# A change to a kernel

A Trainium2 kernel in Tile for eight cores. Each change is traced through the code before it is run; then its result is given, and at the end why.

## The inputs

From the reference program:

~~~python
D_MODEL = 2048
BATCH = 1
SEQ = 256
DEPTH = 1
GRID_W = 64
N_MEM = 256
HEAD_DIM = 128
NA_HEADS = 8
NA_WIN_ROWS = 8
NA_WIN_COLS = 16
SG_GROUPS = 4
SG_CHUNK = 128
MEM_HEADS = 4
D_NA = NA_HEADS * HEAD_DIM
D_SG = SG_GROUPS * HEAD_DIM
D_MEM = MEM_HEADS * HEAD_DIM
D_MIX = D_NA + D_SG + D_MEM
D_IN = 3 * D_NA + 2 * D_SG + D_MEM
D_FF = 5632
EPS = 1e-6
NEG_INF = -1e30
kernel_name = "hybrid_natten_gmlp_memxattn_macaron"
_drawn_inputs = setup_float32
def setup_float32(seed: int = 0) -> dict:
    key = jax.random.key(0)
    ks = jax.random.split(key, 32)
    L = DEPTH
    def nrm(k, shape, scale):
        return jax.random.normal(k, shape, jnp.float32) * scale
    def gain(k, shape):
        return 1.0 + 0.05 * jax.random.normal(k, shape, jnp.float32)
    return {
        "x": nrm(ks[0], (BATCH, SEQ, D_MODEL), 1.0),
        "mem": nrm(ks[1], (BATCH, N_MEM, D_MODEL), 1.0),
        "ffn1_norm_pre": gain(ks[2], (L, D_MODEL)),
        "ffn1_w_gate_up": nrm(ks[3], (L, D_MODEL, 2 * D_FF), D_MODEL ** -0.5),
        "ffn1_w_down": nrm(ks[4], (L, D_FF, D_MODEL), D_FF ** -0.5),
        "ffn1_norm_post": gain(ks[5], (L, D_MODEL)),
        "mix_norm_pre": gain(ks[6], (L, D_MODEL)),
        "mem_norm": gain(ks[7], (L, D_MODEL)),
        "w_in": nrm(ks[8], (L, D_MODEL, D_IN), D_MODEL ** -0.5),
        "w_mem_kv": nrm(ks[9], (L, D_MODEL, 2 * D_MEM), D_MODEL ** -0.5),
        "na_rpb": nrm(ks[10], (L, NA_HEADS, 2 * NA_WIN_ROWS - 1, 2 * NA_WIN_COLS - 1), 0.1),
        "sg_ln_gain": gain(ks[11], (L, SG_GROUPS, HEAD_DIM)),
        "sg_ln_bias": nrm(ks[12], (L, SG_GROUPS, HEAD_DIM), 0.02),
        "sg_w_spatial": nrm(ks[13], (L, SG_GROUPS, SG_CHUNK, SG_CHUNK), SG_CHUNK ** -0.5),
        "sg_b_spatial": nrm(ks[14], (L, SG_GROUPS, SG_CHUNK), 0.02),
        "out_norm_na": gain(ks[15], (L, D_NA)),
        "out_norm_sg": gain(ks[16], (L, D_SG)),
        "out_norm_mem": gain(ks[17], (L, D_MEM)),
        "w_out": nrm(ks[18], (L, D_MIX, D_MODEL), D_MIX ** -0.5),
        "mix_norm_post": gain(ks[19], (L, D_MODEL)),
        "ffn2_norm_pre": gain(ks[20], (L, D_MODEL)),
        "ffn2_w_gate_up": nrm(ks[21], (L, D_MODEL, 2 * D_FF), D_MODEL ** -0.5),
        "ffn2_w_down": nrm(ks[22], (L, D_FF, D_MODEL), D_FF ** -0.5),
        "ffn2_norm_post": gain(ks[23], (L, D_MODEL)),
        "final_norm": gain(ks[24], (L, D_MODEL)),
    }
def setup_float32(seed=0):
    import zlib
    import numpy as np
    out = dict(_drawn_inputs(seed))
    spreads = {}
    factors = {'sg_ln_gain': 3.228,
     'sg_ln_bias': 8.0,
     'sg_b_spatial': 8.0,
     'out_norm_sg': 3.215,
     'out_norm_mem': 3.365,
     'ffn2_norm_post': 3.634}
    for name, (base, spread) in spreads.items():
        noise = np.random.default_rng([zlib.crc32(name.encode()), seed]).standard_normal(out[name].shape)
        drawn = base * np.exp(spread * noise) if base else spread * noise
        out[name] = __import__('jax').numpy.asarray(drawn.astype(out[name].dtype))
    for name, factor in factors.items():
        out[name] = (out[name] * factor).astype(out[name].dtype)
    return out
def setup_inputs():
    return {k: jnp.asarray(v).astype(jnp.bfloat16) for k, v in setup_float32(0).items()}
~~~

## The kernel

This version passes the check below. Parts that the changes do not touch are left out, as marked.

~~~python
from concourse import bass, mybir
BF = mybir.dt.bfloat16
F32 = mybir.dt.float32
A = mybir.AluOpType
AF = mybir.ActivationFunctionType
AX = mybir.AxisListType
ALL = [list(range(8))]
D = 2048
KT = 16
EPS = 1e-6
NEG = -1e30
SCALE = 128 ** -0.5
def input_shard_spec():
    return {}
class K:
    def __init__(self, tc, ins, out):
        self.tc, self.nc, self.ins, self.out = tc, tc.nc, ins, out
# ... lines 18 to 44 left out
    def load(self, us, out, in_):
        self.loads.append((us, out, in_))
    def pull(self, us, after=None):
        while self.loads and us > 0:
            t, o, i = self.loads.pop(0)
            us -= t
            d = self.nc.sync.dma_start(out=o, in_=i)
            if after is not None:
                self.tc.add_manual_dep(d.ins, after.ins.name, mybir.DependencyInfo(
                    mybir.DependencyClass.Sync, mybir.DependencyReason.DATA), reason="load behind exchange")
                after = None
    def pull_all(self, tile):
        n = max([i + 1 for i, (_, o, _) in enumerate(self.loads) if o.tensor is tile[:].tensor], default=0)
        self.pull(sum(l[0] for l in self.loads[:n]) - 0.01 if n else 0)
    def load_x(self):
        nc, cp, q = self.nc, self.cp, self.nc.sync
        self.rows = cp.tile([16, 128], BF, name="rows")
        self.xin = [self.xp.tile([128, D], BF, name="xin") for _ in range(2)]
        q.dma_start(out=self.xin[0][:, 0:1024], in_=self.ins["x"][0, 0:128, 0:1024])
        q.dma_start(out=self.xin[0][:, 1024:2048], in_=self.ins["x"][0, 0:128, 1024:2048])
        q.dma_start(out=self.rows[0:16, :], in_=self.ins["ffn1_norm_pre"][0].rearrange("(k f) -> k f", f=128))
        self.load_x1()
    def load_x1(self):
        self.nc.sync.dma_start(out=self.xin[1][:], in_=self.ins["x"][0, 128:256, :])
    def load_small1(self):
        nc, cp, ins, pid, grp = self.nc, self.cp, self.ins, self.pid, self.grp
        q = nc.sync
        self.rows2 = cp.tile([64, 128], BF, name="rows2")
        nc.gpsimd.memset(self.rows2[:], 0.0)
        q.dma_start(out=self.rows2[0:16, :], in_=ins["mem_norm"][0].rearrange("(k f) -> k f", f=128))
        q.dma_start(out=self.rows2[32:33, :], in_=ins["out_norm_na"][0:1, bass.ds(pid * 128, 128)])
        q.dma_start(out=self.rows2[33:34, :], in_=ins["out_norm_sg"][0:1, bass.ds(grp * 128, 128)])
        q.dma_start(out=self.rows2[34:35, :], in_=ins["out_norm_mem"][0:1, bass.ds(grp * 128, 128)])
        self.xres = []
        for hf in range(2):
            t = cp.tile([128, 256], BF, name=f"xres{hf}")
            q.dma_start(out=t[:], in_=ins["x"][0, bass.ds(pid * 16 + hf * 128, 16), :].rearrange("t (c f) -> t c f", f=256))
            self.xres.append(t)
        self.g = {}
        self.load_gain("ffn1_norm_post")
        self.load_gain("mix_norm_pre")
# ... lines 86 to 103 stand in the diff
            t = cp.tile([128, 4, 64], BF, name=f"bmr{hf}")
# ... lines 105 to 111 stand in the diff
    def col_gains(self, rows, name):
        nc = self.nc
        n = rows.shape[0]
        ps = self.ptp.tile([128, n], BF, name="tp")
        nc.tensor.transpose(ps[:], rows[:], self.ident[0:n, 0:n])
        t = self.cp.tile([128, n], F32, name=name)
        nc.vector.tensor_copy(t[:], ps[:])
        return t
    def prep_late(self):
        nc, cp = self.nc, self.cp
        ps = self.ptp.tile([128, 128], BF, name="tp")
        nc.tensor.transpose(ps[:], self.wsr[:], self.ident[:])
        self.wsT = cp.tile([128, 128], BF, name="wsT")
        nc.scalar.copy(self.wsT[:], ps[:])
        self.bm = []
        for hf in range(2):
            psb = self.ptp.tile([128, 256], F32, name="tp")
            nc.tensor.matmul(psb[:], self.flip[:], self.bmr[hf][:].rearrange("p a b -> p (a b)"), start=True, stop=True)
            t = cp.tile([128, 4, 64], F32, name=f"bm{hf}")
            nc.scalar.copy(t[:].rearrange("p a b -> p (a b)"), psb[:])
            for rr in range(2):
                v = t[rr * 64:(rr + 1) * 64]
                nc.gpsimd.affine_select(out=v[:, :, 16:64], in_=v[:, :, 16:64], compare_op=A.is_gt, fill=NEG,
                                        base=8 - 16, pattern=[[0, 4], [-1, 48]], channel_multiplier=1)
                nc.gpsimd.affine_select(out=v[:, :, 0:48], in_=v[:, :, 0:48], compare_op=A.is_ge, fill=NEG,
                                        base=8, pattern=[[0, 4], [1, 48]], channel_multiplier=-1)
            self.bm.append(t)
    def rsqrt(self, dst, src, n=1):
        self.nc.gpsimd.tensor_tensor(out=dst, in0=src, in1=self.mhalf[:, 0:n], op=A.pow)
    def transpose_x(self, hf, xT, gcol):
        nc = self.nc
        x = self.xin[hf]
        for k4 in range(4):
            ps = self.pacc.tile([128, 4, 128], BF, name="acc")
# ... lines 146 to 169 left out
        ps = self.ptp.tile([128, 128], F32, name="tp")
# ... lines 171 to 186 left out
    def gu(self, wgu, xk, rbc, hT, hf):
        nc = self.nc
        bank = [self.pacc.tile([128, 4, 128], F32, name="acc") for _ in range(3)]
# ... lines 190 to 192 left out
        def mm(k, n):
# ... lines 194 to 208 left out
        t = self.sm.tile([128, 6, 128], F32, name="gt")
        t2 = self.sm.tile([128, 5, 128], F32, name="gt2")
        s = self.sm.tile([128, 6, 128], F32, name="gs")
        def scale(o, i, n):
# ... lines 213 to 222 left out
    def down(self, wd, hT, hf, sems):
        nc, cc = self.nc, self.cc
        wv = wd[:].rearrange("p j (c i f) -> p j i c f", c=8, i=2)
        recv = self.recv[hf]
        for i in range(2):
            part = self.bp.tile([128, 8, 128], BF, name="part", bufs=3)
            for q in range(2):
                ps = self.pacc.tile([128, 512], F32, name="acc")
                for j in range(6):
                    lo = 0 if j < 5 else 64
# ... lines 233 to 242 left out
                if q == 1:
                    inc = cc.remote_dma_broadcast_einops(recv[:, :, i, :], part[:], remote_sem=sems[i],
                                                         rearrange="R (S p) c f -> S (p c) R f")
                    cc.wait_inc(sems[i], inc, acquire=[recv[:, :, i, :]])
# ... lines 247 to 249 left out
        ps = self.ptp.tile([128, 1], F32, name="tp")
        for n, c in enumerate(cols):
            nc.tensor.matmul(ps[:], self.bd[:].rearrange("p a b -> p (a b)"), c, start=(n == 0), stop=(n == len(cols) - 1))
        t = self.sm.tile([128, 2], F32, name="rr", bufs=4)
# ... lines 254 to 260 left out
    def chain(self, src, gpost, gnext, hres, hresg, w, sems, dst, rdst, keep, final):
        nc, cc = self.nc, self.cc
        ss = self.sm.tile([128, 4], F32, name="css", bufs=2)
        fg = self.sm.tile([128, 256], F32, name="fg", bufs=2)
        kind, f = src
        for i in range(2):
            sl = slice(i * 128, i * 128 + 128)
            if kind == "sum":
                ps = self.pacc.tile([128, 128], F32, name="acc")
# ... lines 270 to 272 left out
            else:
                fi = f[:, sl]
            junk = self.sm.tile([128, 256], BF, name="junkc", bufs=2)
            nc.scalar.activation(junk[:, sl], fi, AF.Square, accum_out=ss[:, i:i + 1])
            nc.vector.tensor_tensor(out=fg[:, sl], in0=fi, in1=gpost[:, sl], op=A.mult)
        yield
        fgp = self.sm.tile([128, 256], F32, name="fgp", bufs=2)
        nc.vector.tensor_tensor(out=fgp[:], in0=fg[:], in1=gnext[:], op=A.mult)
        r = self.row_r([ss[:, 0:1], ss[:, 1:2]], w)
        h = self.cp.tile([128, 256], F32, name=keep, bufs=2)
        if final:
            hg = self.sm.tile([128, 256], F32, name="s", bufs=2)
        else:
            hg = self.sm.tile([128, 256], BF, name="hg", bufs=2)
        if not final:
            nc.vector.scalar_tensor_tensor(out=hg[:], in0=fgp[:], scalar=r, in1=hresg[:], op0=A.mult, op1=A.add)
        nc.vector.scalar_tensor_tensor(out=h[:], in0=fg[:], scalar=r, in1=hres[:], op0=A.mult, op1=A.add)
        if final:
            nc.vector.scalar_tensor_tensor(out=hg[:], in0=fgp[:], scalar=r, in1=hresg[:], op0=A.mult, op1=A.add)
        junk = self.sm.tile([128, 256], BF, name="junkc", bufs=2)
        yield
        if final:
            nc.scalar.activation(junk[:], h[:], AF.Square, accum_out=ss[:, 2:3])
            r2 = self.row_r([ss[:, 2:3]], 1.0)
            o = self.bp.tile([128, 256], BF, name="fin", bufs=2)
            nc.vector.tensor_scalar(out=o[:], in0=hg[:], scalar1=r2, scalar2=None, op0=A.mult)
            inc = cc.remote_dma_broadcast_einops(dst[:], o[:], remote_sem=sems[0], repeat="R p f -> S p R f")
            cc.wait_inc(sems[0], inc, acquire=[dst[:]])
            yield
            return
        snd = self.bp.tile([128, 16, 8, 2], BF, name="snd", bufs=2)
        for i in range(2):
            ps = self.ptp.tile([128, 16, 8], BF, name="tp")
            nc.tensor.transpose(ps[:].rearrange("p t c -> p (t c)"), hg[:, i * 128:(i + 1) * 128], self.ident[:])
# ... lines 307 to 313 stand in the diff
        nc.scalar.activation(junk[:], h[:], AF.Square, accum_out=ss[:, 2:3])
        yield
        r2 = self.row_r([ss[:, 2:3]], 1.0)
        m16 = self.sm.tile([128, 16], F32, name="m16", bufs=2)
        nc.vector.tensor_scalar(out=m16[:], in0=self.bd16[:], scalar1=r2, scalar2=None, op0=A.mult)
        yield
# ... lines 320 to 326 stand in the diff
        yield
    def load_mixer(self, parts):
        nc, pid, grp = self.nc, self.pid, self.grp
        w = self.ins["w_in"][0].rearrange("(k p) f -> p k f", p=128)
        if 0 in parts:
            self.win = self.wp.tile([128, 6, 16, 128], BF, name="win")
        offs = (pid * 128, pid * 128 + 1024, pid * 128 + 2048, grp * 128 + 3072, grp * 128 + 3584, grp * 128 + 4096)
        for s in parts:
            for k in range(0, 16, 4):
                self.load(0.73, self.win[:, s, k:k + 4], w[:, k:k + 4, bass.ds(offs[s], 128)])
    def load_mem(self):
        nc, grp = self.nc, self.grp
        wk = self.ins["w_mem_kv"][0].rearrange("(k p) f -> p k f", p=128)
        self.memx = []
        for hf in range(2):
            t = self.xp.tile([128, D], BF, name="xin")
            self.load(1.57, t[:], self.ins["mem"][0, hf * 128:(hf + 1) * 128, :])
            self.memx.append(t)
    def load_wkv(self):
        nc, grp = self.nc, self.grp
        wk = self.ins["w_mem_kv"][0].rearrange("(k p) f -> p k f", p=128)
        self.wkv = self.wp.tile([128, 2, 16, 128], BF, name="wkv")
        for s, off in enumerate((grp * 128, grp * 128 + 512)):
            for k in range(0, 16, 4):
                self.load(0.73, self.wkv[:, s, k:k + 4], wk[:, k:k + 4, bass.ds(off, 128)])
    def load_wout(self):
        nc, pid = self.nc, self.pid
        w = self.ins["w_out"][0].rearrange("(k p) f -> p k f", p=128)
        self.wout = self.wp.tile([128, 16, 256], BF, name="wout")
        for k in range(0, 16, 8):
            self.load(1.57, self.wout[:, k:k + 8], w[:, k:k + 8, bass.ds(pid * 256, 256)])
    def mem_norm(self):
        for hf in range(2):
            r = self.tok_r(self.memx[hf])
            self.nc.vector.tensor_scalar(out=self.memx[hf][:], in0=self.memx[hf][:], scalar1=r, scalar2=None, op0=A.mult)
    def mem_T(self):
        nc = self.nc
        self.memT = self.bp.tile([128, 16, 256], BF, name="xT")
        for hf in range(2):
            x = self.memx[hf]
            for k4 in range(4):
                ps = self.ptp.tile([128, 4, 128], BF, name="tp")
                for kk in range(4):
# ... lines 370 to 376 stand in the diff
        memT = self.memT
        self.kmT = self.cp.tile([128, 256], BF, name="kmT")
        self.vm = self.cp.tile([128, 2, 128], BF, name="vm")
        ps = self.pacc.tile([128, 256], F32, name="acc")
        for k in range(16):
            nc.tensor.matmul(ps[:], self.wkv[:, 0, k, :], memT[:, k, :], start=(k == 0), stop=(k == 15))
            if k % 4 == 3:
                yield
        nc.scalar.copy(self.kmT[:], ps[:])
        ps = self.pacc.tile([128, 2, 128], F32, name="acc")
        for m in range(2):
            for k in range(16):
                nc.tensor.matmul(ps[:, m, :], memT[:, k, m * 128:(m + 1) * 128], self.wkv[:, 1, k, :],
                                 start=(k == 0), stop=(k == 15))
                if k % 8 == 7:
                    yield
        nc.scalar.copy(self.vm[:], ps[:])
    def proj_na(self, hf):
        nc = self.nc
        xk = self.xn1[:, hf].rearrange("p r (t k) -> p k (r t)", k=16)
        rb = self.rn1[:, hf].rearrange("p r t -> p (r t)")
        ps = self.pacc.tile([128, 2, 128], F32, name="acc")
        for s in range(2):
            for k in range(16):
                nc.tensor.matmul(ps[:, s, :], self.win[:, s, k, :], xk[:, k, :], start=(k == 0), stop=(k == 15))
                if k % 8 == 7:
                    yield
        nc.vector.tensor_tensor(out=self.qkv[:, 0:2, hf, :], in0=ps[:], in1=rb.unsqueeze(1).broadcast_to([128, 2, 128]), op=A.mult)
        ps = self.pacc.tile([128, 128], F32, name="acc")
        for k in range(16):
            nc.tensor.matmul(ps[:], xk[:, k, :], self.win[:, 2, k, :], start=(k == 0), stop=(k == 15))
            if k == 7:
                yield
        nc.scalar.copy(self.qkv[:, 2, hf, :], ps[:])
        yield
    def select_unit(self):
        nc = self.nc
        self.xsel = self.bp.tile([128, 16, 256], BF, name="xT")[:, 0:8].rearrange("p a b -> p (a b)")
        nc.vector.tensor_copy(self.xsel[:], self.xn1[:, bass.ds(self.half, 1)].rearrange("p o r f -> p (o r f)"))
        self.rsel = self.sm.tile([128, 128], F32, name="rsel")
        nc.vector.tensor_copy(self.rsel[:], self.rn1[:, bass.ds(self.half, 1)].rearrange("p o r t -> p (o r t)"))
        self.rcol = self.sm.tile([128, 1], F32, name="rcol")
        j = self.sm.tile([128, 128], F32, name="dg")
        nc.vector.tensor_tensor_reduce(out=j[:], in0=self.rsel[:], in1=self.ident[:], scale=1.0, scalar=0.0,
                                       op0=A.mult, op1=A.add, accum_out=self.rcol[:])
    def proj_unit(self):
        nc = self.nc
        xk = self.xsel.rearrange("p (r t k) -> p k (r t)", k=16, r=8)
        ps = self.pacc.tile([128, 128], F32, name="acc")
        for k in range(16):
            nc.tensor.matmul(ps[:], self.win[:, 5, k, :], xk[:, k, :], start=(k == 0), stop=(k == 15))
            if k == 7:
                yield
        self.qm = self.sm.tile([128, 128], BF, name="qm")
        nc.vector.tensor_tensor(out=self.qm[:], in0=ps[:], in1=self.rsel[:], op=A.mult)
        yield
        self.gs = self.sm.tile([128, 6, 128], F32, name="gs")
        self.uv = self.gs[:, 4:6].rearrange("p a b -> p (a b)")
        ps = self.pacc.tile([128, 128], F32, name="acc")
        for k in range(16):
            nc.tensor.matmul(ps[:], xk[:, k, :], self.win[:, 4, k, :], start=(k == 0), stop=(k == 15))
            if k == 7:
                yield
        nc.scalar.activation(self.uv[:, 128:256], ps[:], AF.Copy, scale=self.rcol[:])
        yield
        ps = self.pacc.tile([128, 128], F32, name="acc")
        for k in range(16):
            nc.tensor.matmul(ps[:], self.win[:, 3, k, :], xk[:, k, :], start=(k == 0), stop=(k == 15))
            if k == 7:
                yield
        nc.vector.tensor_tensor(out=self.uv[:, 0:128], in0=ps[:], in1=self.rsel[:], op=A.mult)
        yield
    def attn(self, slot):
        nc = self.nc
        ps = self.pacc.tile([128, 256], F32, name="acc")
        s = self.sm.tile([128, 256], F32, name="s", bufs=2)
        if slot < 2:
            nc.tensor.matmul(ps[:], self.qkv[:, 0, slot, :], self.qkv[:, 1].rearrange("p a b -> p (a b)"), start=True, stop=True)
            nc.vector.scalar_tensor_tensor(out=s[:], in0=ps[:], scalar=SCALE, in1=self.bm[slot][:].rearrange("p a b -> p (a b)"),
                                           op0=A.mult, op1=A.add)
            v, gcol, src = self.qkv[:, 2], 32, s
        else:
            nc.tensor.matmul(ps[:], self.qm[:], self.kmT[:], start=True, stop=True)
            v, gcol, src = self.vm[:], 34, ps
        st = self.sm.tile([128, 4], F32, name="st", bufs=2)
        nc.vector.tensor_reduce(out=st[:, 0:1], in_=src[:], axis=AX.X, op=A.max, negate=True)
        sc = 1.0
        if slot == 3:
            nc.vector.tensor_scalar(out=st[:, 0:1], in0=st[:, 0:1], scalar1=SCALE, scalar2=None, op0=A.mult)
            sc = SCALE
        p = self.sm.tile([128, 256], BF, name="p", bufs=2)
        nc.scalar.activation(p[:], src[:], AF.Exp, bias=st[:, 0:1], scale=sc, accum_out=st[:, 1:2])
        nc.vector.reciprocal(st[:, 2:3], st[:, 1:2])
        pn = self.sm.tile([128, 256], BF, name="pn", bufs=2)
        if slot < 2:
            nc.vector.scalar_tensor_tensor(out=pn[:], in0=p[:], scalar=st[:, 2:3], in1=self.rn1[:].rearrange("p h r t -> p (h r t)"),
                                           op0=A.mult, op1=A.mult)
        else:
            nc.vector.tensor_scalar(out=pn[:], in0=p[:], scalar1=st[:, 2:3], scalar2=None, op0=A.mult)
        yield
        pst = self.ptp.tile([128, 2, 128], BF, name="tp")
        for m in range(2):
            nc.tensor.transpose(pst[:, m, :], pn[:, m * 128:(m + 1) * 128], self.ident[:])
        pT = self.sm.tile([128, 2, 128], BF, name="pT", bufs=2)
        nc.vector.tensor_copy(pT[:], pst[:])
        yield
        ps = self.pacc.tile([128, 128], F32, name="acc")
        for m in range(2):
            nc.tensor.matmul(ps[:], v[:, m, :], pT[:, m, :], start=(m == 0), stop=(m == 1))
        yield from self.emit_y(ps[:], gcol, slot)
    def emit_y(self, yT, gcol, slot):
        nc, cc = self.nc, self.cc
        self.evy = nc.vector.tensor_scalar(out=self.ysend[:, slot, :], in0=yT, scalar1=self.gcol2[:, gcol:gcol + 1], scalar2=None, op0=A.mult)
        sem = self.sem_y[slot]
        inc = cc.remote_dma_broadcast_einops(self.yall[:, :, slot, :], self.ysend[:, slot, :], remote_sem=sem,
                                             repeat="R p f -> S p R f")
        cc.wait_inc(sem, inc, acquire=[self.yall[:, :, slot, :]])
        sq = self.sm.tile([128, 128], BF, name="sq", bufs=2)
        nc.scalar.activation(sq[:], yT, AF.Square)
# ... lines 496 to 571 stand in the diff
    def run(self):
        nc, tc, ins, cc = self.nc, self.tc, self.ins, self.cc
        pid = nc.partition_id()
        self.pid = pid
        self.grp = pid // 2
        self.half = pid % 2
        with tc.manual_schedule():
            self.body()
    def body(self):
        nc, tc, ins, cc = self.nc, self.tc, self.ins, self.cc
        s = iter(cc.sems)
# ... lines 583 to 589 stand in the diff
        self.load_x()
        self.consts()
        wgu1 = self.load_gu(ins["ffn1_w_gate_up"], True)
        wd1 = self.load_wd(ins["ffn1_w_down"])
        self.pull(99)
        gcol = self.col_gains(self.rows, "gcol")
        xT = self.bp.tile([128, 16, 256], BF, name="xT")
        self.transpose_x(0, xT, gcol)
        self.transpose_x(1, xT, gcol)
        rx = self.cp.tile([128, 2, 128], F32, name="rx")
        hT = self.bp.tile([128, 6, 256], BF, name="hT")
        ga = self.gu(wgu1, lambda k: xT[:, k, 0:128], rx[:, 0], hT, 0)
        gb = self.gu(wgu1, lambda k: xT[:, k, 128:256], rx[:, 1], hT, 1)
        rr = [self.tok_r(self.xin[hf]) for hf in range(2)]
        for k in range(12):
            take(ga, 1)
            take(gb, 1)
# ... lines 607 to 614 stand in the diff
        self.load_wout()
        take(ga)
        take(gb)
        wgu2 = self.load_gu(ins["ffn2_w_gate_up"], False)
        nc.scalar.preload_act_table_set("exp_and_others")
        hres = self.xres
        hresg = [self.pre_res(hres[hf], self.g["mix_norm_pre"]) for hf in range(2)]
        def ch1(hf):
            return self.chain(("sum", self.recv[hf]), self.g["ffn1_norm_post"], self.g["mix_norm_pre"], hres[hf], hresg[hf], 0.5,
                              sem_c[hf], self.xn1[:, hf], self.rn1[:, hf], "h1", False)
        da, db, ca, cb = self.down(wd1, hT, 0, sem_d[0]), self.down(wd1, hT, 1, sem_d[1]), ch1(0), ch1(1)
# ... lines 626 to 635 stand in the diff
        self.pull(1.4, self.ev)
# ... lines 637 to 729 stand in the diff
            return self.chain(("sum", self.recv[hf]), self.g["ffn2_norm_post"], self.g["final_norm"], h2[hf], hresg[hf], 0.5,
# ... lines 731 to 743 stand in the diff
def take(gen, n=10 ** 9):
    for _ in range(n):
        if next(gen, gen) is gen:
            return
def kernel(tc, ins, outs):
    k = K(tc, ins, outs[0])
    with tc.sbuf_pool(name="cp", bufs=1) as k.cp, tc.sbuf_pool(name="wp", bufs=1) as k.wp, \
            tc.sbuf_pool(name="xp", bufs=2) as k.xp, tc.sbuf_pool(name="bp", bufs=1) as k.bp, \
            tc.sbuf_pool(name="sm", bufs=1) as k.sm, tc.sbuf_pool(name="rp", bufs=1) as rp, \
            tc.psum_pool(name="pacc", bufs=6) as k.pacc, tc.psum_pool(name="ptp", bufs=2) as k.ptp:
        k.recv = [rp.tile([128, 8, 2, 128], BF, name=f"recv{i}") for i in range(2)]
        k.xn1 = rp.tile([128, 2, 8, 256], BF, name="xn1")
        k.xn2 = [k.xn1[:, 0], k.xn1[:, 1]]
# ... lines 757 to 766 stand in the diff
~~~

## The check

Each version is built for the chip and then run in the instruction-level simulator with its race detector on. The run must end, and the outputs must be finite and agree with the reference within bounds. A version can fail by a data race, a semaphore race, a deadlock, NaN or inf, wrong values, a read of memory that it has not written, or a refusal by the build. The simulator fills memory that was never written with NaN and refuses most reads of bytes that still belong to an earlier tile. Tile gives a tile its slot at its first write; tiles of one tag take their slots in the order in which the code first writes them, while other ready work may be reordered; a deadlock over slots is found when the kernel is built. The race detector takes semaphore waits and drains, with what follows from them, as order. Queue order serves between TensorE's matmuls and transposes, except in the row-tile case below; on another engine it does not order a compute instruction's write after an earlier compute instruction's read, whatever the distance. It also counts as data races, when nothing orders them, two engines on one PSUM bank and 32-partition quadrant, reads included; two matmuls from different row tiles of one tiling mode into one bank and quadrant; and two Pool instructions in which different Q7 cores both read or both write the same 16 partitions, the cores being counted from each operand's start partition. A wait on an engine's compute instruction covers its earlier compute instructions. Most reads of SBUF or PSUM bytes last written under another tensor's name are refused, padding included.

## Change 1, to the kernel above

~~~diff
--- before.py
+++ after.py
@@ -86,18 +86,17 @@
     def load_gain(self, n):
         t = self.cp.tile([128, 256], BF, name="g_" + n)
         a = self.ins[n][0, 0:1]
-        self.nc.sync.dma_start(out=t[:], in_=bass.AP(a.tensor, 0, [[0, 16], [256, 8], [1, 256]]))
+        self.load(0.2, t[:], bass.AP(a.tensor, 0, [[0, 16], [256, 8], [1, 256]]))
         self.g[n] = t
     def load_small2(self):
         nc, cp, ins, pid, grp = self.nc, self.cp, self.ins, self.pid, self.grp
-        q = nc.sync
         self.lng = cp.tile([128, 128], BF, name="lng")
         self.lnb = cp.tile([128, 128], BF, name="lnb")
         self.bsb = cp.tile([128, 128], BF, name="bsb")
         self.wsr = cp.tile([128, 128], BF, name="wsr")
         for t, n in ((self.lng, "sg_ln_gain"), (self.lnb, "sg_ln_bias"), (self.bsb, "sg_b_spatial")):
-            q.dma_start(out=t[:], in_=ins[n][0, bass.ds(grp, 1), :].broadcast_to([128, 128]))
-        q.dma_start(out=self.wsr[:], in_=ins["sg_w_spatial"][0, bass.ds(grp, 1), :, :].rearrange("o p q -> (o p) q"))
+            self.load(0.18, t[:], ins[n][0, bass.ds(grp, 1), :].broadcast_to([128, 128]))
+        self.load(0.18, self.wsr[:], ins["sg_w_spatial"][0, bass.ds(grp, 1), :, :].rearrange("o p q -> (o p) q"))
         self.bmr = []
         a = ins["na_rpb"][0, bass.ds(pid, 1), 0:1, 0:1]
         for hf in range(2):
@@ -105,7 +104,7 @@
             for rr in range(2):
                 r = hf * 2 + rr
                 src = bass.AP(a.tensor, a.offset + ((7 - r) * 31 - 48), [[1, 64], [31, 4], [1, 64]])
-                q.dma_start(out=t[rr * 64:(rr + 1) * 64], in_=src)
+                self.load(0.18, t[rr * 64:(rr + 1) * 64], src)
             self.bmr.append(t)
         for n in ("mix_norm_post", "ffn2_norm_pre", "ffn2_norm_post", "final_norm"):
             self.load_gain(n)
@@ -307,7 +306,7 @@
             if i == 0:
                 nc.scalar.copy(snd[:, :, :, i], ps[:])
             else:
-                self.ev = nc.vector.tensor_copy(snd[:, :, :, i], ps[:])
+                nc.vector.tensor_copy(snd[:, :, :, i], ps[:])
         inc = cc.remote_dma_broadcast_einops(dst[:], snd[:].rearrange("p t c i -> p (t c i)"), remote_sem=sems[0],
                                              repeat="R p f -> S p R f")
         cc.wait_inc(sems[0], inc, acquire=[dst[:]])
@@ -320,7 +319,7 @@
         ps = self.ptp.tile([128, 16], F32, name="tp")
         nc.tensor.matmul(ps[:], self.ones128[:], m16[:], start=True, stop=True)
         r16 = self.bp.tile([128, 16], F32, name="r16", bufs=2)
-        nc.vector.tensor_copy(r16[:], ps[:])
+        self.ev = nc.vector.tensor_copy(r16[:], ps[:])
         inc = cc.remote_dma_broadcast_einops(rdst, r16[:], remote_sem=sems[1], repeat="R p f -> S p R f")
         cc.wait_inc(sems[1], inc, acquire=[rdst])
         self.hout = h
@@ -370,7 +369,12 @@
                     k = k4 * 4 + kk
                     nc.tensor.transpose(ps[:, kk, :], x[:, k * 128:(k + 1) * 128], self.ident[:])
                 o = self.memT[:, k4 * 4:k4 * 4 + 4, hf * 128:(hf + 1) * 128]
-                nc.vector.tensor_tensor(out=o, in0=ps[:], in1=self.gcol2[:, k4 * 4:k4 * 4 + 4].unsqueeze(2).broadcast_to([128, 4, 128]), op=A.mult)
+                if k4 % 2 == 0:
+                    nc.vector.tensor_tensor(out=o, in0=ps[:], in1=self.gcol2[:, k4 * 4:k4 * 4 + 4].unsqueeze(2).broadcast_to([128, 4, 128]), op=A.mult)
+                else:
+                    for kk in range(4):
+                        k = k4 * 4 + kk
+                        nc.scalar.activation(o[:, kk, :], ps[:, kk, :], AF.Copy, scale=self.gcol2[:, k:k + 1])
                 yield
     def mem_kv(self):
         nc = self.nc
@@ -496,76 +500,85 @@
         yield
         ps = self.ptp.tile([128, 1], F32, name="tp")
         nc.tensor.matmul(ps[:], sq[:], self.ones[:], start=True, stop=True)
-        nc.vector.tensor_copy(self.sst[:, slot:slot + 1], ps[:])
-        yield
-    def spatial(self):
-        nc = self.nc
-        x = self.uv
+        c = (0, 1, 3, 2)[slot]
+        nc.vector.tensor_copy(self.sst[:, c:c + 1], ps[:])
+        yield
+    def gelu2(self, o, x, n):
+        nc = self.nc
         c0 = (2 / 3.141592653589793) ** 0.5
-        tt = self.sm.tile([128, 6, 128], F32, name="gt")
-        a, b, c = [tt[:, 2 * n:2 * n + 2].rearrange("p a b -> p (a b)") for n in range(3)]
+        a, b, c, th = [self.gt[:, n, :] for n in range(4)]
         nc.scalar.activation(a, x, AF.Square)
         nc.vector.tensor_scalar(out=b, in0=a, scalar1=c0 * 0.044715, scalar2=c0, op0=A.mult, op1=A.add)
         nc.vector.tensor_tensor(out=c, in0=b, in1=x, op=A.mult)
-        th, y2 = [self.gs[:, 2 * n:2 * n + 2].rearrange("p a b -> p (a b)") for n in range(2)]
         nc.scalar.activation(th, c, AF.Tanh)
-        nc.vector.scalar_tensor_tensor(out=y2, in0=th, scalar=1.0, in1=x, op0=A.add, op1=A.mult)
+        nc.vector.scalar_tensor_tensor(out=o, in0=th, scalar=1.0, in1=x, op0=A.add, op1=A.mult)
+    def spatial_v(self):
+        nc = self.nc
+        self.gt = self.sm.tile([128, 6, 128], F32, name="gt")
+        y2 = self.gs[:, 2, :]
+        self.gelu2(y2, self.uv[:, 128:256], 0)
         bs = self.sm.tile([128, 6], F32, name="bs")
-        nc.vector.bn_stats(bs[:], y2[:, 128:256])
+        nc.vector.bn_stats(bs[:], y2)
         mv = self.sm.tile([128, 4], F32, name="mv")
         nc.vector.bn_aggr(mv[:, 0:2], bs[:])
         nc.vector.tensor_scalar(out=mv[:, 2:3], in0=mv[:, 1:2], scalar1=4 * EPS, scalar2=None, op0=A.add)
         self.rsqrt(mv[:, 3:4], mv[:, 2:3])
         v1 = self.sm.tile([128, 128], F32, name="v1")
-        nc.vector.tensor_scalar(out=v1[:], in0=y2[:, 128:256], scalar1=mv[:, 0:1], scalar2=mv[:, 3:4], op0=A.subtract, op1=A.mult)
+        nc.vector.tensor_scalar(out=v1[:], in0=y2, scalar1=mv[:, 0:1], scalar2=mv[:, 3:4], op0=A.subtract, op1=A.mult)
         v2 = self.sm.tile([128, 128], F32, name="v2")
         nc.vector.tensor_tensor(out=v2[:], in0=v1[:], in1=self.lng[:], op=A.mult)
-        vn = self.sm.tile([128, 128], BF, name="vn")
-        nc.vector.tensor_tensor(out=vn[:], in0=v2[:], in1=self.lnb[:], op=A.add)
-        yield
+        self.vn = self.sm.tile([128, 128], BF, name="vn")
+        nc.vector.tensor_tensor(out=self.vn[:], in0=v2[:], in1=self.lnb[:], op=A.add)
+    def spatial_u(self):
+        self.gelu2(self.gs[:, 3, :], self.uv[:, 0:128], 0)
+    def spatial(self):
+        nc = self.nc
         psm = self.pacc.tile([128, 128], F32, name="acc")
-        nc.tensor.matmul(psm[:], vn[:], self.wsT[:], start=True, stop=True)
+        nc.tensor.matmul(psm[:], self.vn[:], self.wsT[:], start=True, stop=True)
         mx = self.sm.tile([128, 128], F32, name="v1")
         nc.vector.tensor_tensor(out=mx[:], in0=psm[:], in1=self.bsb[:], op=A.add)
         ysg = self.sm.tile([128, 128], F32, name="v2")
-        nc.vector.scalar_tensor_tensor(out=ysg[:], in0=mx[:], scalar=0.5, in1=y2[:, 0:128], op0=A.mult, op1=A.mult)
+        nc.vector.scalar_tensor_tensor(out=ysg[:], in0=mx[:], scalar=0.5, in1=self.gs[:, 3, :], op0=A.mult, op1=A.mult)
         yield from self.emit_y(ysg[:], 33, 2)
-    def send_ss(self):
+    def send_ss(self, lo):
         nc, cc = self.nc, self.cc
-        inc = cc.remote_dma_broadcast_einops(self.ssall[:], self.sst[:], remote_sem=self.sem_ss, repeat="R p f -> S p R f")
-        cc.wait_inc(self.sem_ss, inc, acquire=[self.ssall[:]])
-    def branch_r(self, hf):
-        nc = self.nc
-        t = self.sm.tile([128, 8], F32, name=f"br{hf}")
-        v = self.ssall[:].rearrange("p (g n) s -> p s n g", n=2)
-        nc.vector.tensor_reduce(out=t[:, 0:1], in_=self.ssall[:, :, hf], axis=AX.X, op=A.add)
-        nc.vector.tensor_reduce(out=t[:, 1:3], in_=v[:, 2:4, hf, :], axis=AX.X, op=A.add)
-        nc.vector.tensor_scalar(out=t[:, 3:4], in0=t[:, 0:1], scalar1=1.0 / 1024, scalar2=EPS, op0=A.mult, op1=A.add)
-        nc.vector.tensor_scalar(out=t[:, 4:6], in0=t[:, 1:3], scalar1=1.0 / 512, scalar2=EPS, op0=A.mult, op1=A.add)
-        r = self.sm.tile([128, 3], F32, name=f"brr{hf}")
-        self.rsqrt(r[:], t[:, 3:6], 3)
-        return r
-    def out_half(self, hf, r, sem):
+        sl = slice(0, 3) if lo == 0 else slice(3, 4)
+        dst = self.ssall[lo > 0]
+        inc = cc.remote_dma_broadcast_einops(dst[:], self.sst[:, sl], remote_sem=self.sem_ss[lo > 0], repeat="R p f -> S p R f")
+        cc.wait_inc(self.sem_ss[lo > 0], inc, acquire=[dst[:]])
+    def branch_r(self):
+        nc = self.nc
+        t = self.sm.tile([128, 8], F32, name="br0")
+        nc.vector.tensor_reduce(out=t[:, 0:2], in_=self.ssall[0][:, :, 0:2].rearrange("p r s -> p s r"), axis=AX.X, op=A.add)
+        nc.vector.tensor_reduce(out=t[:, 2:4], in_=self.ssall[0][:, :, 2].rearrange("p (g n) -> p n g", n=2), axis=AX.X, op=A.add)
+        nc.vector.tensor_scalar(out=t[:, 4:6], in0=t[:, 0:2], scalar1=1.0 / 1024, scalar2=EPS, op0=A.mult, op1=A.add)
+        nc.vector.tensor_scalar(out=t[:, 6:8], in0=t[:, 2:4], scalar1=1.0 / 512, scalar2=EPS, op0=A.mult, op1=A.add)
+        self.rb = self.sm.tile([128, 4], F32, name="brr0")
+        self.rsqrt(self.rb[:], t[:, 4:8], 4)
+    def branch_r_sg(self):
+        nc = self.nc
+        t = self.sm.tile([128, 4], F32, name="br1")
+        nc.vector.tensor_reduce(out=t[:, 0:2], in_=self.ssall[1][:, :, 0].rearrange("p (g n) -> p n g", n=2), axis=AX.X, op=A.add)
+        nc.vector.tensor_scalar(out=t[:, 2:4], in0=t[:, 0:2], scalar1=1.0 / 512, scalar2=EPS, op0=A.mult, op1=A.add)
+        self.rs = self.sm.tile([128, 2], F32, name="brr1")
+        self.rsqrt(self.rs[:], t[:, 2:4], 2)
+    def out_mm(self, hf, slot):
+        nc = self.nc
+        ps = self.pacc.tile([128, 256], F32, name="acc")
+        if slot == 0:
+            for h in range(8):
+                nc.tensor.matmul(ps[:], self.yall[:, h, hf, :], self.wout[:, h, :], start=(h == 0), stop=(h == 7))
+        else:
+            for g in range(4):
+                nc.tensor.matmul(ps[:], self.yall[:, 2 * g + hf, slot, :], self.wout[:, 4 * slot + g, :], start=(g == 0), stop=(g == 3))
+        return ps
+    def out_send(self, hf, t1, ps, sem):
         nc, cc = self.nc, self.cc
-        ps0 = self.pacc.tile([128, 256], F32, name="acc")
-        ps1 = self.pacc.tile([128, 256], F32, name="acc")
-        ps2 = self.pacc.tile([128, 256], F32, name="acc")
-        for h in range(8):
-            nc.tensor.matmul(ps0[:], self.yall[:, h, hf, :], self.wout[:, h, :], start=(h == 0), stop=(h == 7))
-        for b in range(2):
-            o = ps1[:] if b == 0 else ps2[:]
-            for g in range(4):
-                nc.tensor.matmul(o, self.yall[:, 2 * g + hf, 2 + b, :], self.wout[:, 8 + 4 * b + g, :], start=(g == 0), stop=(g == 3))
-        t0 = self.sm.tile([128, 256], F32, name="s", bufs=2)
-        nc.scalar.activation(t0[:], ps0[:], AF.Copy, scale=r[:, 0:1])
-        t1 = self.sm.tile([128, 256], F32, name="s", bufs=2)
-        nc.vector.scalar_tensor_tensor(out=t1[:], in0=ps1[:], scalar=r[:, 1:2], in1=t0[:], op0=A.mult, op1=A.add)
-        o = self.bp.tile([128, 256], BF, name="osnd")
-        self.evo = nc.vector.scalar_tensor_tensor(out=o[:], in0=ps2[:], scalar=r[:, 2:3], in1=t1[:], op0=A.mult, op1=A.add)
+        o = self.bp.tile([128, 256], BF, name="fin", bufs=2)
+        self.ev = nc.vector.scalar_tensor_tensor(out=o[:], in0=ps[:], scalar=self.rs[:, hf:hf + 1], in1=t1[:], op0=A.mult, op1=A.add)
         dst = self.orecv[hf]
         inc = cc.remote_dma_broadcast_einops(dst[:], o[:], remote_sem=sem, rearrange="R (S p) f -> S (p R) f")
         cc.wait_inc(sem, inc, acquire=[dst[:]])
-        yield
     def store(self, hf):
         v = self.out[0, hf * 128:hf * 128 + 128, :].rearrange("(r t) (c f) -> (t c) r f", r=8, c=8)
         self.nc.sync.dma_start(out=v, in_=self.gat[hf][:])
@@ -583,7 +596,7 @@
         sem_d = [[next(s), next(s)] for _ in range(4)]
         sem_c = [[next(s), next(s)] for _ in range(6)]
         self.sem_y = [next(s) for _ in range(4)]
-        self.sem_ss = next(s)
+        self.sem_ss = [next(s), next(s)]
         sem_o = [next(s), next(s)]
         self.loads = []
         nc.scalar.preload_act_table_set("silu_and_others")
@@ -607,8 +620,10 @@
             if k in (7, 9):
                 self.bcast_r(rr[k // 9], rx[:, k // 9])
         self.load_small1()
+        self.pull(99)
         self.load_mixer((0, 1, 2))
         self.pull(2.0)
+        self.load_small2()
         self.load_mem()
         self.load_wkv()
         self.load_mixer((5, 4, 3))
@@ -626,10 +641,11 @@
         self.qkv = self.cp.tile([128, 3, 2, 128], BF, name="qkv")
         self.ysend = self.bp.tile([128, 4, 128], BF, name="ysend")
         self.sst = self.bp.tile([128, 4], F32, name="sst")
+        self.gcol2 = self.col_gains(self.rows2, "gcol2")
         take(da, 4)
-        self.pull(2.6, self.ev)
+        self.pull(2.8, self.ev)
         take(da)
-        self.pull(2.6, self.ev)
+        self.pull(4.3, self.ev)
         take(db, 3)
         take(ca, 1)
         take(db, 1)
@@ -637,93 +653,104 @@
         take(ca, 1)
         take(db, 1)
         take(ca, 1)
-        self.pull(1.4, self.ev)
         take(db, 1)
         take(ca, 1)
         take(db, 1)
         take(ca)
         h1a = self.hout
+        self.pull(3, self.ev)
         take(db)
-        self.pull(3.6, self.ev)
+        self.pull(5, self.ev)
         wd2 = self.load_wd(ins["ffn2_w_down"])
-        pa = self.proj_na(0)
+        pa, pb, mk, mt, pu = self.proj_na(0), self.proj_na(1), self.mem_kv(), self.mem_T(), self.proj_unit()
+        self.pull_all(self.memx[1])
+        self.mem_norm()
         take(cb, 1)
         take(pa, 1)
         take(cb, 1)
         take(pa, 2)
         take(cb, 1)
-        self.pull(6, self.ev)
-        self.load_small2()
         take(pa, 1)
         take(cb, 1)
         take(pa, 1)
         take(cb)
         h1b = self.hout
+        hs = [h1a, h1b]
         take(pa)
-        self.gcol2 = self.col_gains(self.rows2, "gcol2")
-        self.pull_all(self.memx[1])
-        self.mem_norm()
-        take(self.mem_T())
-        hs = [h1a, h1b]
-        take(self.proj_na(1))
+        self.pull(7, self.ev)
+        self.pull_all(self.wkv)
+        take(mt)
+        self.prep_late()
+        take(mk, 4)
         self.select_unit()
-        self.prep_late()
-        self.pull_all(self.wkv)
-        take(self.mem_kv())
+        take(pb)
+        na0, na1, mm = self.attn(0), self.attn(1), self.attn(3)
         self.pull_all(self.win)
-        na0, na1 = self.attn(0), self.attn(1)
-        pu = self.proj_unit()
         take(na0, 1)
         take(na1, 1)
-        take(pu, 3)
+        take(mk)
         take(na0, 1)
-        take(pu, 1)
         take(na1, 1)
+        take(pu, 2)
+        take(mm, 1)
         take(na0, 1)
-        self.pull(6, self.evy)
+        take(na1, 1)
         take(pu, 2)
-        mm = self.attn(3)
+        self.spatial_v()
+        self.pull(2, self.evy)
         take(mm, 1)
-        take(na1, 1)
         take(na0)
         take(na1)
+        take(mm, 1)
+        self.pull(2, self.evy)
         take(pu)
+        self.spatial_u()
+        take(mm)
+        self.send_ss(0)
         sp = self.spatial()
         take(sp, 1)
-        take(mm)
+        self.pull_all(self.wout)
+        self.pull(2, self.evy)
         take(sp)
-        self.send_ss()
-        self.pull(4, self.evy)
+        self.send_ss(1)
         nc.scalar.preload_act_table_set("silu_and_others")
         hresg = [self.pre_res(hs[hf], self.g["ffn2_norm_pre"]) for hf in range(2)]
-        r = [self.branch_r(hf) for hf in range(2)]
+        self.branch_r()
+        self.branch_r_sg()
+        t1 = []
+        for hf in range(2):
+            ps0 = self.out_mm(hf, 0)
+            ps3 = self.out_mm(hf, 3)
+            t0 = self.sm.tile([128, 256], F32, name="s", bufs=2)
+            nc.scalar.activation(t0[:], ps0[:], AF.Copy, scale=self.rb[:, hf:hf + 1])
+            t = self.sm.tile([128, 256], F32, name="fg", bufs=2)
+            nc.vector.scalar_tensor_tensor(out=t[:], in0=ps3[:], scalar=self.rb[:, 2 + hf:3 + hf], in1=t0[:], op0=A.mult, op1=A.add)
+            t1.append(t)
+        for hf in range(2):
+            self.out_send(hf, t1[hf], self.out_mm(hf, 2), sem_o[hf])
+        self.pull(4, self.ev)
         def ch2(hf):
             return self.chain(("sb", self.orecv[hf]), self.g["mix_norm_post"], self.g["ffn2_norm_pre"], hs[hf], hresg[hf], 1.0,
                               sem_c[2 + hf], self.xn2[hf], self.rn2[:, hf], "h2", False)
-        self.pull_all(self.wout)
-        take(self.out_half(0, r[0], sem_o[0]))
-        take(self.out_half(1, r[1], sem_o[1]))
-        self.pull(2, self.evo)
         ca, cb = ch2(0), ch2(1)
         take(ca, 2)
-        take(cb, 1)
+        take(cb, 2)
         take(ca, 1)
         take(cb, 1)
         take(ca, 1)
         take(cb, 1)
-        self.pull(99, self.ev)
         take(ca)
         h2a = self.hout
+        take(cb)
+        h2 = [h2a, self.hout]
+        self.pull(99, self.ev)
         hT2 = self.bp.tile([128, 6, 256], BF, name="hT")
         xk = [x[:].rearrange("p r (t k) -> p k (r t)", k=16) for x in self.xn2]
         ga, gb = [self.gu(wgu2, lambda k, hf=hf: xk[hf][:, k, :], self.rn2[:, hf].rearrange("p r t -> p (r t)"), hT2, hf) for hf in range(2)]
-        self.pull_all(wgu2)
-        take(ga, 1)
-        take(cb, 1)
-        take(ga, 1)
-        take(cb)
-        h2 = [h2a, self.hout]
         hresg = [self.pre_res(h2[hf], self.g["final_norm"]) for hf in range(2)]
+        for k in range(12):
+            take(ga, 1)
+            take(gb, 1)
         take(ga)
         take(gb)
         def ch3(hf):
@@ -731,13 +758,12 @@
                               sem_c[4 + hf], self.gat[hf], None, "h1", True)
         take(self.down(wd2, hT2, 0, sem_d[2]))
         db, ca = self.down(wd2, hT2, 1, sem_d[3]), ch3(0)
-        take(db, 4)
+        take(db, 3)
         take(ca, 1)
-        take(db, 1)
+        take(db, 2)
         take(ca, 1)
-        take(db, 1)
+        take(db)
         take(ca)
-        take(db)
         self.store(0)
         take(ch3(1))
         self.store(1)
@@ -757,10 +783,10 @@
         k.rn1 = rp.tile([128, 2, 8, 16], F32, name="rn1")
         k.rn2 = rp.tile([128, 2, 8, 16], F32, name="rn2")
         k.yall = rp.tile([128, 8, 4, 128], BF, name="yall")
-        k.ssall = rp.tile([128, 8, 4], F32, name="ssall")
+        k.ssall = [rp.tile([128, 8, 3], F32, name="ssall0"), rp.tile([128, 8, 1], F32, name="ssall1")]
         k.orecv = [rp.tile([128, 256], BF, name=f"orecv{i}") for i in range(2)]
         yf = k.yall[:].rearrange("p r s f -> p (r s f)")
         k.gat = [yf[:, i * 2048:(i + 1) * 2048].rearrange("p (r f) -> p r f", r=8) for i in range(2)]
-        outs_ = [t[:] for t in (*k.recv, k.xn1, k.rn1, k.rn2, k.yall, k.ssall, *k.orecv)]
-        with tc.collective(replica_groups=ALL, shared_outs=outs_, sems=28) as k.cc:
+        outs_ = [t[:] for t in (*k.recv, k.xn1, k.rn1, k.rn2, k.yall, *k.ssall, *k.orecv)]
+        with tc.collective(replica_groups=ALL, shared_outs=outs_, sems=30) as k.cc:
             k.run()
~~~

### Trace

1. Hunks, in order.
- `load_gain`, `load_small2`: DMAs are queued through `self.load`; touches `g_*`, `lng`, `lnb`, `bsb`, `wsr`, `bmr`.
- `chain`: `self.ev` moves from the `snd` copy to the `r16` copy.
- `mem_T`: odd `k4` groups are evacuated by ScalarE from the bf16 "tp" tile with scale `gcol2[:, k:k+1]`.
- `emit_y`: the `sst` column becomes `(0,1,3,2)[slot]`.
- `spatial` splits into `gelu2`, `spatial_v`, `spatial_u`, `spatial`; tags "gt", "gs", "vn", "v1", "v2".
- `send_ss(lo)`, `branch_r`, `branch_r_sg`, `out_mm`, `out_send`: two `ssall` tiles, `rb`, `rs`; the output tile takes tag "fin".
- `sem_ss` becomes two semaphores; `sems=30`.
- `body`: new pulls, earlier `gcol2` and `mem_norm`, reordered generators, `t1` on tag "fg", interleaved `ga`/`gb` in FFN2.

2. Is every queued load issued before its first reader? `self.pull(99)` after `load_small1` empties the queue, so both first gains precede `pre_res`. The queue then holds win0-2 (12×0.73), small2 (4×0.18, 4×0.18, 4×0.2), memx (2×1.57), wkv, win 5/4/3, wout and wgu2. `pull(2.0)` issues 3 win loads. `pull(2.8)` issues 4: 2.8−2.92 < 0. `pull(4.3)` issues the last 5 (3.65), then 0.65 covers `lng`, `lnb`, `bsb`, `wsr`. `pull(1.4)` issues 4 `bmr` (0.72) and 4 gains (0.68 → −0.12). `pull(3)` issues both memx loads. All win0-2 loads precede `take(pa, 1)`; `wsr` and `bmr` precede `prep_late`. `pull_all(wkv)`, `pull_all(win)` and `pull_all(wout)` precede `take(mk, 4)`, `take(pu, 2)` and `out_mm`. `pull(99)` covers wgu2 and wd2 before the FFN2 `gu`. No read comes before its load.

3. Do the pulled loads wait for slots in a cycle? memx needs the "xin" slots, whose readers are `transpose_x`, `tok_r` and left-out lines, all issued before. wgu2 and wd2 loaders are left out; the readers of wgu1 and wd1 end at `take(db)`. Pulls up to `pull(5)` reach no further than wkv (5/0.73 gives 7 loads). The wgu2 loads come later than every `down` of FFN1, so the sync queue is not blocked on them in a cycle.

4. Earlier `gcol2`: `rows2` is memset and DMA-written in `load_small1`, directly, before. `ident[0:64, 0:64]` comes from `consts`. Written before read.

5. Tag "xT", `bp` with bufs=1: `xT`, then `memT`, then `xsel`. The new order is `take(mt)`, `prep_late`, `take(mk, 4)`, `select_unit`, `take(pb)`, attention steps, `take(mk)`. `select_unit` does `self.xsel = self.bp.tile([128, 16, 256], BF, name="xT")` and writes it with `nc.vector.tensor_copy(self.xsel[:], ...)`. The single slot belongs to `memT` until its last reader finishes. Before the change, `take(self.mem_T())`, `proj_na(1)`, `select_unit`, `prep_late`, `take(self.mem_kv())` had the same overlap: `xsel` is written in code before every `memT` reader in `mem_kv`. That order passes, so the `xsel` write can be deferred while other ready work proceeds, as Tile permits.

6. What now depends on the deferred write? `take(mk, 4)` yields at k=3, 7, 11, 15, so all 16 K matmuls into the first `mk` "acc" tile are issued, but `nc.scalar.copy(self.kmT[:], ps[:])` and the V matmuls wait for `take(mk)`. The V tile is an "acc" tile, first written in code order. "acc" order: mkK, pb-qk, pb-v, na0 scores, na1 scores, mkV. Does any of these need `xsel`? `proj_na` reads `xn1`, `win`, `rn1`; the scores read `qkv`, `bm`. None reads `xsel`. The worst case is six live tiles against bufs=6, and the evacuations of pb and of the scores free slots sooner, provided VectorE work is not stuck behind the `xsel` copy.

7. Is it stuck? The body runs under `tc.manual_schedule()`. If VectorE held code order, the `xsel` copy would block pb's `tensor_tensor` into `qkv[:, 0:2, 1]`; the na0 score matmul needs that; on TensorE it precedes the mkV matmuls; those are the last `memT` readers. That would be a cycle. In the old order, apart from the rest of `select_unit` and the `wkv` loads, the instructions between the `xsel` copy and the `memT` readers were `prep_late` (TensorE, ScalarE, Pool) and `mem_kv` (TensorE, ScalarE copies). None needs VectorE after the `xsel` copy: `memT` evacuation came before it. So the old code passes even with strict per-engine code order, and step 5's inference that deferral is shown was wrong. The old order proves nothing about reordering.

8. The cycle by hand with code order per engine. VectorE: `xsel` copy waits for release of `memT`. Release waits for `matmul(ps[:, m, :], memT[:, k, ...], self.wkv[:, 1, k, :])`. TensorE order: pb matmuls, na0 `matmul(ps[:], self.qkv[:, 0, slot, :], self.qkv[:, 1]...)`, na1, then mkV. `qkv[:, 1]` includes hf=1, written by VectorE's `tensor_tensor` in `pb`, issued after the `xsel` copy. The cycle closes. Can reordering break it? If VectorE may run pb's evacuation ahead of the waiting copy, there is no cycle. TensorE alone cannot break it: mkV is an "acc" tile first written after the na0 and na1 score tiles, so it cannot pass them. The kernel's structure, with hand-placed `take` counts under `manual_schedule`, fixes the order per engine by the code, so a waiting copy on VectorE blocks what follows.

9. "gt"/"gs": `gs` is set at the third step of `pu`; `take(pu, 2)` twice reaches `uv[:, 128:256]` written (yields: k7, qm, k7, uv). `spatial_v` follows and reads it. `spatial_u` follows `take(pu)`, which writes `uv[:, 0:128]`. `gs[:, 2]` and `gs[:, 3]` do not overlap `gs[:, 4:6]`. Written before read.

10. `mm` first step follows `take(pu, 2)` (qm written) and `take(mk)` (kmT, vm). In order.

11. Sums of squares: columns 0, 1 are na, column 2 is slot 3 (mem), column 3 is slot 2 (sg). `send_ss(0)` follows `take(na0)`, `take(na1)`, `take(mm)`. `rb` = [na0, na1, mem0, mem1]; rank = 2g+n with n the half. `out_mm` slot 2 uses wout 8+g and slot 3 uses 12+g, as before. The values agree.

12. Semaphores: 8+12+4+2+2 = 28 ≤ 30, each used once. "fin" tiles: two sends, then two final outputs, bufs=2. "fg": `t1` holds two slots, freed by `out_send` before `ch2`. FFN2 `ga`+`gb` take 3+3 = 6 banks, with earlier "acc" tiles already consumed. ScalarE and VectorE in `mem_T` read different "tp" tiles.

13. Weighing. Loads, values and semaphores close. The one fault is the "xT" slot: the `xsel` write now stands on VectorE ahead of pb's evacuation, while the last `memT` readers depend on that evacuation through the "acc" order. It escapes only if the manual schedule lets VectorE work pass the waiting copy. The forecast is a slot deadlock found at build.

Verdict before the run: it deadlocks (chance of passing: 30 in 100).

### Result

The version deadlocked.

~~~text
concourse.bass_interp.DeadlockException: Deadlock detected!
Tile xT_1150 (needed by I-1151, InstTensorCopy from kernel.py::419) is waiting for a slot of tag 'xT' (without tag= or offset=, a tile's tag is its name) of pool 'bp' (bufs=1); all of that tag's slots are held by xT_1034.
If the tiles on a line above must be live at the same time, raise bufs= for their tag or give some of them another tag.
Core 0, ins I-1153, InstTensorCopy from kernel.py::421 deadlocked waiting for instruction I-1151, InstTensorCopy from kernel.py::419 to start in instruction I-1153
Core 0, ins I-1156, InstCustomDveAnt from kernel.py::424 deadlocked waiting for instruction I-1153, InstTensorCopy from kernel.py::421 to complete in instruction I-1156
Core 0, ins I-1190, InstTensorTensor from kernel.py::408 deadlocked waiting for instruction I-1156, InstCustomDveAnt from kernel.py::424 to start in instruction I-1190
Core 0, ins I-1214, InstMatmult from kernel.py::458 deadlocked waiting for instruction I-1190, InstTensorTensor from kernel.py::408 to complete in instruction I-1214
Core 0, ins I-1215, InstTensorScalarPtr from kernel.py::459 deadlocked waiting for instruction I-1214, InstMatmult from kernel.py::458 to complete in instruction I-1215
Core 0, ins I-1215, InstTensorScalarPtr from kernel.py::459 deadlocked waiting for instruction I-1190, InstTensorTensor from kernel.py::408 to start in instruction I-1215
Core 0, ins I-1217, InstTensorReduce from kernel.py::466 deadlocked waiting for instruction I-1215, InstTensorScalarPtr from kernel.py::459 to complete in instruction I-1217
Core 0, ins I-1219, InstActivation from kernel.py::472 deadlocked waiting for instruction I-1215, InstTensorScalarPtr from kernel.py::459 to complete in instruction I-1219
Core 0, ins I-1219, InstActivation from kernel.py::472 deadlocked waiting for instruction I-1217, InstTensorReduce from kernel.py::466 to complete in instruction I-1219
Core 0, ins I-1220, InstReciprocal from kernels/til
~~~

## Trying a fix

Steps 7 and 8 found it: `xT_1150` is `xsel`, written by I-1151, `xT_1034` is `memT`, I-1190 is pb's evacuation, I-1214 the na0 score. The cut message omits the mkV readers. `select_unit` must follow `take(mk)`, which keeps the new interleaving.

~~~diff
--- before.py
+++ after.py
@@ -683,5 +683,4 @@
         self.prep_late()
         take(mk, 4)
-        self.select_unit()
         take(pb)
         na0, na1, mm = self.attn(0), self.attn(1), self.attn(3)
@@ -690,4 +689,5 @@
         take(na1, 1)
         take(mk)
+        self.select_unit()
         take(na0, 1)
         take(na1, 1)
~~~

Every `memT` reader now precedes the `xsel` write in code, and pb's evacuation no longer stands behind it. `xsel`, `rsel` and `rcol` are first read in `take(pu, 2)`, still later. The six "acc" tiles from mkK to mkV fit bufs=6 and are evacuated by earlier VectorE or ScalarE work. What remains is a race or slot fault in the many other reordered lines that the deadlock hid, left-out lines included; that risk is moderate. Chance of passing: 80 in 100.

The patched version passed the check.

The run confirms that moving `select_unit` behind `take(mk)` cures the deadlock; the patched version was not run on a chip. The three VectorE instructions give up their place before pb and the first attention steps. "must follow" is too strong: before the change `select_unit` stood ahead of all of `mem_kv`, and that version passed. Taking the rest of `mk` directly behind `select_unit`, before `take(pb)`, would also remove this cycle, at the cost of the new interleaving. "first read in `take(pu, 2)`" is false for `rsel`: `tensor_tensor_reduce` inside `select_unit` reads it.

## Why change 1 failed

Tag "xT" has one slot in `bp`, and a slot is released only after the tile's last access, here `memT`'s last reader. So the first write of `xsel` may precede `memT` readers in code only if none of them depends on work behind that write on VectorE. The change broke this by putting `take(pb)` and the first attention steps between the two. Before it, `prep_late` and `mem_kv` stood there, and neither needed VectorE work issued behind that write.

On a chip. The build stops while the instructions are being ordered, so no program exists and nothing reaches a chip.

The trace in hindsight. Step 8 decided it, after step 7 withdrew step 5's inference. The result settles the doubt of steps 8 and 13: VectorE work did not pass the waiting copy. Step 5's last sentence is the false inference, since the old order passing does not show that such work can pass.

Step 3's "5/0.73 gives 7 loads" holds because `pull(3)` took both memx loads first; 7 of the 8 wkv loads is right. Step 6's "six live tiles" recounts to six. Step 12's total of 28 semaphores is right, but "each used once" is not exact: the final `chain` returns after using only `sems[0]`, so `sem_c[4][1]` and `sem_c[5][1]` are never used, which has no bearing on the result.

Step 3 rested on the left-out wgu2 and wd2 loaders and "xin" readers. Step 8's per-engine order under `manual_schedule` was an inference, which the result bears out for VectorE. The patched version passed, so no second fault stood behind the deadlock in the check.

To carry over. When generators are re-interleaved under a manual schedule, check every tag whose slots may all be held, which with bufs=1 means at every new tile. If the new tile's first write is issued before the last accesses of the old tile whose slot it needs, none of those accesses may depend on that write or on work issued behind it on the writer's engine.
